# Output projection re-tiled: the w_out stream chunks, the PSUM accumulation units that consume them, and their place in the cross-attention step list

A Trainium2 kernel in Tile, reviewed for correctness before it was run.

## The reference

~~~python
import math
import jax, jax.numpy as jnp
from jax import lax
import numpy as np
D_MODEL = 1024
BATCH = 1
SEQ = 512
DEPTH = 1
HEAD_DIM = 64
FOX_HEADS = 8
FOX_WIDTH = FOX_HEADS * HEAD_DIM
DIFF_HEADS = 4
DIFF_QK_WIDTH = DIFF_HEADS * 2 * HEAD_DIM
DIFF_V_DIM = 2 * HEAD_DIM
DIFF_V_WIDTH = DIFF_HEADS * DIFF_V_DIM
IN_WIDTH = 3 * FOX_WIDTH + FOX_HEADS + 2 * DIFF_QK_WIDTH + DIFF_V_WIDTH + 2 * D_MODEL
MEM_LEN = 256
CROSS_HEADS = 4
CROSS_WIDTH = CROSS_HEADS * HEAD_DIM
N_GROUPS = 4
EXPERTS_PER_GROUP = 8
N_EXPERTS = N_GROUPS * EXPERTS_PER_GROUP
TOP_K = 2
D_FF_EXPERT = 512
MOE_BLOCK = 256
Q_BLOCK = 128
ROPE_THETA = 10000.0
NORM_EPS = 1e-6
SUBLN_EPS = 1e-5
FGATE_BIAS_INIT = 3.0
kernel_name = 'hybrid_fox_diffattn_hmoe_block'
def _rms_norm(t, g, eps=NORM_EPS):
    tf = t.astype(jnp.float32)
    tf = tf * lax.rsqrt(jnp.mean(tf * tf, axis=-1, keepdims=True) + eps)
    return (tf * g.astype(jnp.float32)).astype(t.dtype)
def _split_heads(t, n):
    b, s, w = t.shape
    return t.reshape(b, s, n, w // n).transpose(0, 2, 1, 3)
def _merge_heads(t):
    b, h, s, d = t.shape
    return t.transpose(0, 2, 1, 3).reshape(b, s, h * d)
def _in_offsets():
    sizes = (FOX_WIDTH, FOX_WIDTH, FOX_WIDTH, FOX_HEADS, DIFF_QK_WIDTH, DIFF_QK_WIDTH,
             DIFF_V_WIDTH, D_MODEL, D_MODEL)
    return [int(o) for o in np.cumsum(sizes)[:-1]]
def _rope_tables(positions, dtype):
    half = HEAD_DIM // 2
    inv_freq = ROPE_THETA ** (-jnp.arange(half, dtype=jnp.float32) * 2.0 / HEAD_DIM)
    ang = positions.astype(jnp.float32)[..., None] * inv_freq
    cos = jnp.cos(ang)[:, :, None, None, :].astype(dtype)
    sin = jnp.sin(ang)[:, :, None, None, :].astype(dtype)
    return cos, sin
def _rope(t, cos, sin):
    half = t.shape[-1] // 2
    t1, t2 = t[..., :half], t[..., half:]
    return jnp.concatenate([t1 * cos - t2 * sin, t2 * cos + t1 * sin], axis=-1)
def _causal_mask(q0, q1):
    qpos = q0 + jnp.arange(q1 - q0)
    kpos = jnp.arange(q1)
    return qpos[:, None] >= kpos[None, :]
def _fox_attention(q, k, v, log_f):
    c = jnp.cumsum(log_f, axis=-1)
    scale = HEAD_DIM ** -0.5
    n_q = q.shape[2]
    outs = []
    for blk in range(n_q // Q_BLOCK):
        q0, q1 = blk * Q_BLOCK, (blk + 1) * Q_BLOCK
        s = jnp.einsum('bhqd,bhkd->bhqk', q[:, :, q0:q1], k[:, :, :q1]).astype(jnp.float32) * scale
        s = s + c[:, :, q0:q1, None] - c[:, :, None, :q1]
        s = jnp.where(_causal_mask(q0, q1), s, -jnp.inf)
        p = jax.nn.softmax(s, axis=-1).astype(v.dtype)
        outs.append(jnp.einsum('bhqk,bhkd->bhqd', p, v[:, :, :q1]))
    return jnp.concatenate(outs, axis=2)
def _diff_attention(q1, q2, k1, k2, v, lam):
    scale = HEAD_DIM ** -0.5
    n_q = q1.shape[2]
    outs = []
    for blk in range(n_q // Q_BLOCK):
        q0, qe = blk * Q_BLOCK, (blk + 1) * Q_BLOCK
        mask = _causal_mask(q0, qe)
        s1 = jnp.einsum('bhqd,bhkd->bhqk', q1[:, :, q0:qe], k1[:, :, :qe]).astype(jnp.float32) * scale
        s2 = jnp.einsum('bhqd,bhkd->bhqk', q2[:, :, q0:qe], k2[:, :, :qe]).astype(jnp.float32) * scale
        p1 = jax.nn.softmax(jnp.where(mask, s1, -jnp.inf), axis=-1)
        p2 = jax.nn.softmax(jnp.where(mask, s2, -jnp.inf), axis=-1)
        a = (p1 - lam * p2).astype(v.dtype)
        outs.append(jnp.einsum('bhqk,bhkd->bhqd', a, v[:, :, :qe]))
    return jnp.concatenate(outs, axis=2)
def _cross_attention(hx, hm, w_q, w_kv, w_o):
    b, m = hm.shape[0], hm.shape[1]
    q = _split_heads(hx @ w_q, CROSS_HEADS)
    kv = (hm @ w_kv).reshape(b, m, 2, CROSS_HEADS, HEAD_DIM)
    k = kv[:, :, 0].transpose(0, 2, 1, 3)
    v = kv[:, :, 1].transpose(0, 2, 1, 3)
    s = jnp.einsum('bhsd,bhmd->bhsm', q, k).astype(jnp.float32) * HEAD_DIM ** -0.5
    p = jax.nn.softmax(s, axis=-1).astype(v.dtype)
    return _merge_heads(jnp.einsum('bhsm,bhmd->bhsd', p, v)) @ w_o
def _routed_experts(t, expert_ids, gate_w, w_gate, w_up, w_down):
    n_tok, d = t.shape
    n_assign = n_tok * TOP_K
    flat_e = expert_ids.reshape(n_assign).astype(jnp.int32)
    flat_tok = jnp.arange(n_assign, dtype=jnp.int32) // TOP_K
    flat_w = gate_w.reshape(n_assign)
    order = jnp.argsort(flat_e)
    e_sorted = flat_e[order]
    counts = jnp.zeros((N_EXPERTS,), jnp.int32).at[flat_e].add(1)
    padded = (counts + MOE_BLOCK - 1) // MOE_BLOCK * MOE_BLOCK
    pad_end = jnp.cumsum(padded)
    pad_start = pad_end - padded
    seg_start = jnp.cumsum(counts) - counts
    dest = pad_start[e_sorted] + jnp.arange(n_assign, dtype=jnp.int32) - seg_start[e_sorted]
    n_blocks = -(-n_assign // MOE_BLOCK) + N_EXPERTS
    n_rows = n_blocks * MOE_BLOCK
    row_tok = jnp.full((n_rows,), n_tok, jnp.int32).at[dest].set(flat_tok[order])
    row_w = jnp.zeros((n_rows,), t.dtype).at[dest].set(flat_w[order])
    block_start = jnp.arange(n_blocks, dtype=jnp.int32) * MOE_BLOCK
    block_expert = jnp.minimum(jnp.searchsorted(pad_end, block_start, side='right'), N_EXPERTS - 1)
    t_pad = jnp.concatenate([t, jnp.zeros((1, d), t.dtype)], axis=0)
    xs = t_pad[row_tok].reshape(n_blocks, MOE_BLOCK, d)
    def expert_block(args):
        xb, e = args
        hb = jax.nn.silu(xb @ w_gate[e]) * (xb @ w_up[e])
        return hb @ w_down[e]
    ys = lax.map(expert_block, (xs, block_expert)).reshape(n_rows, d)
    out = jnp.zeros((n_tok + 1, d), t.dtype).at[row_tok].add(ys * row_w[:, None])
    return out[:n_tok]
def _hier_moe(t, w_group, b_group, w_expert, b_expert, w_gate, w_up, w_down):
    n_tok = t.shape[0]
    group_logits = (t @ w_group + b_group).astype(jnp.float32)
    group_prob = jax.nn.softmax(group_logits, axis=-1)
    g_sel = jnp.argmax(group_logits, axis=-1)
    g_w = jnp.take_along_axis(group_prob, g_sel[:, None], axis=-1)
    exp_logits = (t @ w_expert + b_expert).astype(jnp.float32).reshape(n_tok, N_GROUPS, EXPERTS_PER_GROUP)
    sel_logits = jnp.take_along_axis(exp_logits, g_sel[:, None, None], axis=1)[:, 0]
    top_vals, top_idx = lax.top_k(sel_logits, TOP_K)
    weights = jax.nn.softmax(top_vals, axis=-1) * g_w
    expert_ids = g_sel[:, None].astype(jnp.int32) * EXPERTS_PER_GROUP + top_idx.astype(jnp.int32)
    return _routed_experts(t, expert_ids, weights.astype(t.dtype), w_gate, w_up, w_down)
def setup_inputs(seed: int = 0) -> dict:
    key = jax.random.key(seed)
    ks = jax.random.split(key, 32)
    f32 = jnp.float32
    L = DEPTH
    def nrm(k, shape, fan_in):
        return jax.random.normal(k, shape, f32) * fan_in ** -0.5
    def gain(k, shape):
        return 1.0 + 0.02 * jax.random.normal(k, shape, f32)
    return {
        'x': jax.random.normal(ks[0], (BATCH, SEQ, D_MODEL), f32),
        'mem': jax.random.normal(ks[1], (BATCH, MEM_LEN, D_MODEL), f32),
        'positions': jnp.broadcast_to(jnp.arange(SEQ, dtype=jnp.int32), (BATCH, SEQ)),
        'g_mix': gain(ks[2], (L, D_MODEL)),
        'w_in': nrm(ks[3], (L, D_MODEL, IN_WIDTH), D_MODEL),
        'b_fgate': FGATE_BIAS_INIT + 0.1 * jax.random.normal(ks[4], (L, FOX_HEADS), f32),
        'w_branch_a': nrm(ks[5], (L, FOX_WIDTH, D_MODEL), FOX_WIDTH),
        'w_branch_b': nrm(ks[6], (L, DIFF_V_WIDTH, D_MODEL), DIFF_V_WIDTH),
        'w_out': nrm(ks[7], (L, D_MODEL, D_MODEL), D_MODEL),
        'lambda_q1': 0.1 * jax.random.normal(ks[8], (L, HEAD_DIM), f32),
        'lambda_k1': 0.1 * jax.random.normal(ks[9], (L, HEAD_DIM), f32),
        'lambda_q2': 0.1 * jax.random.normal(ks[10], (L, HEAD_DIM), f32),
        'lambda_k2': 0.1 * jax.random.normal(ks[11], (L, HEAD_DIM), f32),
        'g_diff_sub': gain(ks[12], (L, DIFF_V_DIM)),
        'g_cross': gain(ks[13], (L, D_MODEL)),
        'g_mem': gain(ks[14], (L, D_MODEL)),
        'w_cq': nrm(ks[15], (L, D_MODEL, CROSS_WIDTH), D_MODEL),
        'w_ckv': nrm(ks[16], (L, D_MODEL, 2 * CROSS_WIDTH), D_MODEL),
        'w_co': nrm(ks[17], (L, CROSS_WIDTH, D_MODEL), CROSS_WIDTH),
        'g_ffn': gain(ks[18], (L, D_MODEL)),
        'w_group': nrm(ks[19], (L, D_MODEL, N_GROUPS), D_MODEL),
        'b_group': 0.01 * jax.random.normal(ks[20], (L, N_GROUPS), f32),
        'w_expert': nrm(ks[21], (L, D_MODEL, N_EXPERTS), D_MODEL),
        'b_expert': 0.01 * jax.random.normal(ks[22], (L, N_EXPERTS), f32),
        'w_exp_gate': nrm(ks[23], (L, N_EXPERTS, D_MODEL, D_FF_EXPERT), D_MODEL),
        'w_exp_up': nrm(ks[24], (L, N_EXPERTS, D_MODEL, D_FF_EXPERT), D_MODEL),
        'w_exp_down': nrm(ks[25], (L, N_EXPERTS, D_FF_EXPERT, D_MODEL), D_FF_EXPERT),
        'g_final': gain(ks[26], (D_MODEL,)),
    }
def reference(x, mem, positions, g_mix, w_in, b_fgate, w_branch_a, w_branch_b, w_out,
              lambda_q1, lambda_k1, lambda_q2, lambda_k2, g_diff_sub, g_cross, g_mem,
              w_cq, w_ckv, w_co, g_ffn, w_group, b_group, w_expert, b_expert,
              w_exp_gate, w_exp_up, w_exp_down, g_final):
    b, s, d = x.shape
    cos, sin = _rope_tables(positions, x.dtype)
    offsets = _in_offsets()
    for l in range(DEPTH):
        lambda_init = 0.8 - 0.6 * math.exp(-0.3 * l)
        h = _rms_norm(x, g_mix[l])
        fq, fk, fv, f_logit, dq, dk, dv, gate_a, gate_b = jnp.split(h @ w_in[l], offsets, axis=-1)
        log_f = jax.nn.log_sigmoid((f_logit + b_fgate[l]).astype(jnp.float32)).transpose(0, 2, 1)
        y_a = _fox_attention(_split_heads(fq, FOX_HEADS), _split_heads(fk, FOX_HEADS),
                             _split_heads(fv, FOX_HEADS), log_f)
        y_a = _merge_heads(y_a)
        dq = _rope(dq.reshape(b, s, DIFF_HEADS, 2, HEAD_DIM), cos, sin)
        dk = _rope(dk.reshape(b, s, DIFF_HEADS, 2, HEAD_DIM), cos, sin)
        lam = (jnp.exp(jnp.sum(lambda_q1[l].astype(jnp.float32) * lambda_k1[l].astype(jnp.float32)))
               - jnp.exp(jnp.sum(lambda_q2[l].astype(jnp.float32) * lambda_k2[l].astype(jnp.float32)))
               + lambda_init)
        y_b = _diff_attention(dq[:, :, :, 0].transpose(0, 2, 1, 3), dq[:, :, :, 1].transpose(0, 2, 1, 3),
                              dk[:, :, :, 0].transpose(0, 2, 1, 3), dk[:, :, :, 1].transpose(0, 2, 1, 3),
                              _split_heads(dv, DIFF_HEADS), lam)
        y_b = _merge_heads(_rms_norm(y_b, g_diff_sub[l], SUBLN_EPS) * (1.0 - lambda_init))
        merged = (jax.nn.sigmoid(gate_a) * (y_a @ w_branch_a[l])
                  + jax.nn.sigmoid(gate_b) * (y_b @ w_branch_b[l]))
        x = x + merged @ w_out[l]
        x = x + _cross_attention(_rms_norm(x, g_cross[l]), _rms_norm(mem, g_mem[l]),
                                 w_cq[l], w_ckv[l], w_co[l])
        hm = _rms_norm(x, g_ffn[l]).reshape(b * s, d)
        x = x + _hier_moe(hm, w_group[l], b_group[l], w_expert[l], b_expert[l],
                          w_exp_gate[l], w_exp_up[l], w_exp_down[l]).reshape(b, s, d)
    return _rms_norm(x, g_final)
_drawn_inputs = setup_inputs
def setup_inputs(seed=0):
    import zlib
    import numpy as np
    out = dict(_drawn_inputs(seed))
    spreads = {}
    factors = {'lambda_k1': 8.0,
     'lambda_q2': 8.0,
     'g_diff_sub': 2.8,
     'g_cross': 8.0,
     'g_mem': 5.702,
     'b_group': 24.784,
     'b_expert': 50.448,
     'g_final': 7.822,
     'g_ffn': 8.0}
    for name, (base, spread) in spreads.items():
        noise = np.random.default_rng([zlib.crc32(name.encode()), seed]).standard_normal(out[name].shape)
        drawn = base * np.exp(spread * noise) if base else spread * noise
        out[name] = __import__('jax').numpy.asarray(drawn.astype(out[name].dtype))
    for name, factor in factors.items():
        out[name] = (out[name] * factor).astype(out[name].dtype)
    return out
~~~

## The kernel before

This version passed the check below.

Parts that the change does not touch are left out, as marked.

~~~python
import math
from contextlib import ExitStack
from fractions import Fraction
import concourse.bass as bass
import concourse.tile as tile
from concourse import mybir
from concourse.bass import ds
from concourse._compat import with_exitstack
F32 = mybir.dt.float32
F32R = mybir.dt.float32r
BF = mybir.dt.bfloat16
I32 = mybir.dt.int32
AF = mybir.ActivationFunctionType
OP = mybir.AluOpType
AX = mybir.AxisListType
P = 128
D = 1024
S = 512
NT = S // P
KD = D // P
MEM = 256
NE = 32
CAP = 64
QUAD = 4
NEG = -1.0e30
NPG = 18
NLD = 3
NPG2 = 4
RING = 15
EARLY = {10: "Z", 11: "Y"}
FF = 512
# ... lines 32 to 40 left out
):
    nc = tc.nc
    V, A, PE, G = nc.vector, nc.scalar, nc.tensor, nc.gpsimd
    cp = ctx.enter_context(tc.tile_pool(name="cp", bufs=1))
    pgp = ctx.enter_context(tc.tile_pool(name="pgp", bufs=NPG))
    ps = ctx.enter_context(tc.tile_pool(name="ps", bufs=1, space=bass.MemoryType.PSUM))
    ctx.enter_context(tc.manual_schedule())
    wstack, cstack = ExitStack(), ExitStack()
    c2 = cstack.enter_context(tc.tile_pool(name="c2", bufs=1, side="right"))
    c1 = wstack.enter_context(tc.tile_pool(name="c1", bufs=1))
    wk = wstack.enter_context(tc.tile_pool(name="wk", bufs=2))
    def page(shape, dt, name):
        return pgp.tile(list(shape), dt, name=name, tag="pg")
    bufs = {"w": 7, "pt": 5, "xn": 3, "tiny": 32, "ld": NLD}
    def work(shape, dt, name, tag="w"):
        return wk.tile(list(shape), dt, name=name, tag=tag, bufs=bufs[tag])
# ... lines 57 to 62 left out
    def bank(name, tag):
        return ps.tile([P, 512], F32, name=name, tag=tag, bufs={"a": 2, "s": 4, "y": 2}[tag])
# ... lines 65 to 68 left out
    X = [page([P, 2, D], F32, f"x{i}") for i in range(2)]
    def xt(t):
        return X[t // 2][:, t % 2]
    def gvec(src, name, tag="xn"):
# ... lines 73 to 76 left out
    for j in range(2):
        nc.sync.dma_start(xt(0)[:, 512 * j:512 * j + 512], xv[:, 0, 512 * j:512 * j + 512])
    gb = gvec(g_mix, "gb_mix")
    class Stream:
        def __init__(self):
            self.spec, self.raw, self.hl = [], {}, {}
            self.loaded = self.done = self.next = 0
            self.lazy = False
# ... lines 85 to 89 left out
        def load(self, upto):
            while self.loaded < min(upto, 2 * len(self.spec), self.done + self.ahead.get(self.loaded // 2, NLD)):
                i, j = divmod(self.loaded, 2)
                src, k, n = self.spec[i]
                sl = slice(j * k // 2, (j + 1) * k // 2)
# ... lines 95 to 105 left out
        def split(self, upto):
            while self.done < min(upto, 2 * len(self.spec)):
                i, j = divmod(self.done, 2)
                self.load(self.done + 1)
                _, k, n = self.spec[i]
                if j == 0:
                    self.hl[i] = [self.new.get((i, u), page)([P, k, n], F32R, f"w{u}{i}") for u in "hl"]
                hi, lo = self.hl[i]
                sl = slice(j * k // 2, (j + 1) * k // 2)
                split(hi[:, sl], lo[:, sl], self.raw[self.done], G if self.done in self.pool else V)
                self.done += 1
                self.load(self.done + 4)
        def use(self, i, j=0):
            self.split(2 * i + 1 + j)
            self.next = 2 * i + 3 + j
            if not self.lazy:
                self.more()
            return self.hl[i]
        def more(self):
            self.split(self.next)
    def split(hi, lo, src, E=V):
        A.activation(hi, src, AF.Copy)
        E.tensor_tensor(lo, src, hi.bitcast(F32), op=OP.subtract)
    W = Stream()
# ... lines 130 to 145 left out
    W.load(1)
    nc.sync.dma_start(xt(1), xv[:, 1])
    W.load(2)
    for t in range(2, NT):
        nc.sync.dma_start(xt(t), xv[:, t])
    jp = c1.tile([P, P], F32, name="jp")
    G.iota(jp, pattern=[[1, P]], base=0, channel_multiplier=-1, allow_small_or_imprecise_dtypes=True)
    identf = cp.tile([P, P], F32, name="identf")
    V.tensor_scalar(identf, jp, 0.0, None, op0=OP.is_equal)
    epsd = cp.tile([P, 1], F32, name="epsd")
    G.memset(epsd, 1e-6)
    onesf = c1.tile([P, P], F32, name="onesf")
    G.memset(onesf, 1.0)
    onesb = c2.tile([P, P], BF, name="onesb")
    G.memset(onesb, 1.0)
    lg_r = c1.tile([P, KD, 8], F32, name="lg_r")
    def small(src, shape, apl, name, dt=F32):
        t = c1.tile(shape, dt, name=name)
# ... lines 164 to 168 left out
    lamv = c1.tile([P, 4, 64], F32, name="lamv")
# ... lines 170 to 173 left out
    gcc = c1.tile([P, KD], F32, name="gcc")
    nc.gpsimd.dma_start(gcc, g_cross[0].rearrange("(k p) -> p k", p=P))
    gfc = cp.tile([P, KD], F32, name="gfc")
    nc.gpsimd.dma_start(gfc, g_ffn[0].rearrange("(k p) -> p k", p=P))
    gfn = cp.tile([P, KD], F32, name="gfn")
    nc.gpsimd.dma_start(gfn, g_final.rearrange("(k p) -> p k", p=P))
    wr = c2.tile([P, KD, 36], F32, name="wr")
    nc.gpsimd.dma_start(wr[:, :, 0:4], w_group[0].rearrange("(k p) n -> p k n", p=P))
    nc.gpsimd.dma_start(wr[:, :, 4:36], w_expert[0].rearrange("(k p) n -> p k n", p=P))
    br = c2.tile([P, 36], F32, name="br")
# ... lines 184 to 240 left out
    def t4(dst, src, n=4):
        for j in range(n):
            PE.transpose(dst[:, j * P:(j + 1) * P], src[:, j * P:(j + 1) * P], identf)
    def mm3(o, lh, ll, rh, rl, first, last):
        PE.matmul(o, lh, rh, start=first, stop=False)
        PE.matmul(o, lh, rl, start=False, stop=False)
        PE.matmul(o, ll, rh, start=False, stop=last)
    def gemm(o, nk, lh, ll, rh, rl, mid=None):
        for k in range(nk):
            if mid is not None and 2 * k == nk:
                mid()
            mm3(o, lh(k), ll(k), rh(k), rl(k), k == 0, k == nk - 1)
    HH = [page([P, 4, S], F32R, f"hh{q}") for q in range(2)]
    HL = [page([P, 4, S], F32R, f"hl{q}") for q in range(2)]
# ... lines 255 to 257 left out
    def nat_unit(chunk, t, dst, d0, name, nt=1, mid=None):
        wh, wl = W.use(chunk, t // 2)
        o = bank(f"{name}p{t}", "a")
        for i in range(nt):
            sl = slice((t + i) * P, (t + i + 1) * P)
            gemm(o[:, 256 * i:256 * i + 256], KD, lambda k: hk(HH, k, sl), lambda k: hk(HL, k, sl),
                 lambda k: wh[:, k, :], lambda k: wl[:, k, :], mid)
        return lambda: A.activation(dst[:, t:t + nt, d0:d0 + 256],
                                    o[:, 0:256 * nt].rearrange("p (t d) -> p t d", d=256), AF.Copy)
    def t_unit(chunk, j, evac, name):
        wh, wl = W.use(chunk, j)
        o = bank(f"{name}p{j}", "a")
        sl = slice(j * P, (j + 1) * P)
        gemm(o, KD, lambda k: wh[:, k, sl], lambda k: wl[:, k, sl], lambda k: hk(HH, k), lambda k: hk(HL, k))
        return lambda: evac(j, o)
    xn = [rms(xt(0), gb, "nx0", 2)]
    def h_trans(t):
        pts = []
# ... lines 276 to 284 left out
    def h_next(t):
        pts = h_trans(t)
        r = rms_stat(xt(t + 1), f"nx{t + 1}") if t + 1 < NT else None
        h_split(t, pts)
        if r is not None:
            xn.append(rms(xt(t + 1), gb, f"nx{t + 1}", r=r))
    warm = bank("warm", "a")
    for i in range(14):
# ... lines 293 to 295 left out
    h_split(0, pts)
    xn.append(rms(xt(1), gb, "nx1"))
    W.split(2)
    W.lazy = True
# ... lines 300 to 307 left out
    lg = c1.tile([P, KD, 16], F32R, name="lg")
# ... lines 309 to 317 left out
    def fox_unit(c, w, j):
        if c not in fqk:
            fqk[c] = [page([P, 2, 2, S], F32R, f"fqk{c}{u}") for u in "hl"]
        h, l = (t[:, w, j] for t in fqk[c])
        sc = 0.125 if w == 0 else 1.0
# ... lines 323 to 344 left out
    trif = c1.tile([P, P], F32, name="trif")
    V.tensor_scalar(trif, jp, 0.0, None, op0=OP.is_ge)
    identb = c1.tile([P, P], BF, name="identb")
    V.tensor_scalar(identb, jp, 0.0, None, op0=OP.is_equal)
    maskb = c1.tile([P, P], BF, name="maskb")
    V.tensor_scalar(maskb, jp, 0.0, NEG, op0=OP.is_gt, op1=OP.mult)
    ltb = c2.tile([P, P], BF, name="ltb")
    V.tensor_scalar(ltb, jp, 0.0, None, op0=OP.is_ge)
    cT = big("cT", (64, S), F32R)
    jm = c1.tile([64, 8], F32, name="jm")
    G.iota(jm, pattern=[[-1, 8]], base=0, channel_multiplier=1, allow_small_or_imprecise_dtypes=True)
    jm2 = c1.tile([64, 8], F32, name="jm2")
    V.tensor_scalar(jm2, jm, 0.0, -1.0, op0=OP.is_equal, op1=OP.mult)
    V.tensor_scalar(jm, jm, 32.0, -1.0, op0=OP.is_equal, op1=OP.mult)
    sel8 = c1.tile([64, 8], F32R, name="sel8")
# ... lines 360 to 367 left out
    cq = c1.tile([P, NT, 8], F32, name="cq")
# ... lines 369 to 384 left out
    def rotary_angles():
# ... lines 386 to 393 left out
        MAGIC = 1.5 * 2.0 ** 23
# ... lines 395 to 398 left out
        G.tensor_scalar(k, k, -MAGIC, None, op0=OP.add)
        kh, kp = scratch(1), scratch(2)
        G.tensor_scalar(kh, k, 1024 * MAGIC, None, op0=OP.add)
        G.tensor_scalar(kh, kh, -1024 * MAGIC, None, op0=OP.add)
        G.tensor_tensor(k, k, kh, op=OP.subtract)
        rest = turn
        for i in range(4):
            p = cut(float(rest), 11 if i < 3 else 24)
            rest -= Fraction(p)
            for part in (kh, k):
                G.tensor_scalar(kp, part, p, None, op0=OP.mult)
                G.tensor_tensor(ang, ang, kp, op=OP.subtract)
# ... lines 411 to 442 left out
    lam = c1.tile([P, 1], F32, name="lam")
    gs8 = c1.tile([P, 1], F32, name="gs8")
# ... lines 445 to 455 left out
    YAH = page([P, 4, S], F32R, "yah")
    YAL = page([P, 4, S], F32R, "yal")
# ... lines 458 to 528 left out
    swp = c1.tile([P, P], F32R, name="swp")
# ... lines 530 to 534 left out
    def rope_unit(g, w, j):
        if g not in dqk:
            dqk[g] = [page([P, 2, 2, S], F32R, f"dqk{g}{u}") for u in "hl"]
        h, l = (t[:, w, j] for t in dqk[g])
        nm = f"r{g}{w}{j}"
# ... lines 540 to 553 left out
    YB = {}
# ... lines 555 to 639 left out
    M = {}
# ... lines 641 to 665 left out
    def kv_unit(i, j):
        if "k" not in M:
            M["k"] = page([P, 4, MEM], F32R, "kch")
            M["v"] = c2.tile([P, 2, MEM], F32, name="cv")
        wh, wl = W.use(c_kv[i], j)
        o = bank(f"kv{i}{j}", "a")[:, 0:256]
        sl = slice(j * P, (j + 1) * P)
        if i == 0:
            gemm(o, KD, lambda k: wh[:, k, sl], lambda k: wl[:, k, sl], lambda k: M["h"][:, k, :],
                 lambda k: M["l"][:, k, :])
        else:
            gemm(o, KD, lambda k: M["h"][:, k, sl], lambda k: M["l"][:, k, sl], lambda k: wh[:, k, :],
                 lambda k: wl[:, k, :])
        if i == 0:
            return lambda: split(M["k"][:, j], M["k"][:, 2 + j], o)
# ... lines 681 to 694 left out
    GT = {}
    def gate_unit(br_, c, j):
        key = (br_, c // 2)
        if key not in GT:
            GT[key] = page([P, 4, S], F32, f"g{br_}{c // 2}")
        d = GT[key][:, 2 * (c % 2) + j]
        return t_unit((c_ga, c_gb)[br_][c], j, lambda j, o: A.activation(d, o, AF.Tanh, scale=0.5), f"w{br_}{c}")
    MH, ML = {}, {}
    def branch_unit(br_, c, j):
        wh, wl = W.use((c_wa, c_wb)[br_][c], j // 2)
        YH, YL = (YAH, YAL) if br_ == 0 else (YB["h"], YB["l"])
        o = bank(f"br{br_}{c}{j}", "a")
        sl = slice(j * P, (j + 1) * P)
        gemm(o, 4, lambda k: wh[:, k, sl], lambda k: wl[:, k, sl], lambda k: YH[:, k, :], lambda k: YL[:, k, :])
        def evac():
            ga = GT[br_, c][:, j]
            V.scalar_tensor_tensor(ga, ga, 1.0, o, op0=OP.add, op1=OP.mult)
            if br_ == 0:
                return
            if not MH:
                for i in range(2):
                    MH[i] = page([P, KD, S // 2], F32R, f"mh{i}")
                    ML[i] = page([P, KD, S // 2], F32R, f"ml{i}")
            V.tensor_tensor(ga, ga, GT[0, c][:, j], op=OP.add)
            for i in range(2):
                sl = slice(i * S // 2, (i + 1) * S // 2)
                A.activation(MH[i][:, 4 * c + j], ga[:, sl], AF.Copy, scale=0.5)
                V.scalar_tensor_tensor(ML[i][:, 4 * c + j], ga[:, sl], 0.5, MH[i][:, 4 * c + j].bitcast(F32),
                                       op0=OP.mult, op1=OP.subtract)
        return evac
    units = []
    dv = None
    def u_fv1():
        for t in range(0, NT, 2):
            units.append(lambda t=t: nat_unit(c_fv[1], t, fv, 256, "fv1", 2))
    def u_dv(c):
        for t in range(0, NT, 2):
            units.append(lambda t=t: nat_unit(c_dv[c], t, dv, 256 * c, f"dv{c}", 2))
    u_fv1()
    for w in range(2):
        for j in range(2):
            units.append(lambda w=w, j=j: fox_unit(1, w, j))
    for w in range(2):
        for j in range(2):
            units.append(lambda w=w, j=j: rope_unit(0, w, j))
    u_dv(0)
    for w in range(2):
        for j in range(2):
            units.append(lambda w=w, j=j: rope_unit(1, w, j))
    u_dv(1)
    for br_ in range(2):
        for c in range(4):
            for j in range(2):
                if (br_, c) == (1, 3):
                    units.append(lambda j=j: mem_trans(j))
                units.append(lambda br_=br_, c=c, j=j: gate_unit(br_, c, j))
            if (br_, c) == (0, 3):
                units.append(lambda: mem_load())
            if (br_, c) == (1, 0):
                units.append(lambda: mem_stat())
            if (br_, c) in ((1, 1), (1, 2)):
                units.append(lambda c=c: mem_norm(c - 1))
            if (br_, c) == (1, 3):
                for i in range(2):
                    for j in range(2):
                        units.append(lambda i=i, j=j: kv_unit(i, j))
            if c % 2 == 1:
                for j in range(4):
                    units.append(lambda br_=br_, c=c, j=j: branch_unit(br_, c // 2, j))
    wov = w_out[0].rearrange("(k p) n -> p k n", p=P)
    c_wo = [W.add(wov[:, :, 256 * c:256 * c + 256], KD, 256) for c in range(4)]
    c_cq = W.add(w_cq[0].rearrange("(k p) n -> p k n", p=P), KD, 256)
    W.scale[c_cq] = gcc
    c_co = W.add(w_co[0].rearrange("(k p) n -> p k n", p=P), 2, D)
    W.ahead = {c_wo[2]: 4, c_wo[3]: 3, c_cq: 2, c_co: 2}
    W.land = dict.fromkeys(W.ahead)
    units.reverse()
    its = [Fox(pr, b) for pr in range(4) for b in range(NT)] + [Diff(g, b) for g in range(2) for b in range(NT)]
    def unit():
        ev = None
        while ev is None:
            ev = units.pop()()
        return ev
    prev = fin = done = rows = None
    W.lazy = True
    Fox(0, 0).prep()
    for n, it in enumerate(its):
        it.scores()
        it.soft()
        while late:
            late.pop(0)()
        fe = rows() if rows is not None else None
        ev = unit()
        if fe is not None:
            fe()
        fin2 = prev.av() if prev is not None else None
        if n == 1:
            swap_matrix()
        if n == 2:
            rotary_angles()
        if n == 3:
            rotary_tables()
        if n == 4:
            lam_calc()
        if n == 5:
            rotary_spread()
        if n == 7:
            dv = page([P, NT, 512], F32, "dv")
        it.combine()
        if fin is not None and isinstance(done, Diff):
            done.scale()
        W.more()
        if isinstance(it, Diff):
            ev()
            while late:
                late.pop(0)()
            ev = unit()
            W.more()
        it.trans()
        if isinstance(it, Diff):
            it.copy()
            ev()
        else:
            ev()
            it.copy()
        rows = fin
        if isinstance(it, Fox) and it.b == NT - 1 and it.pr < 3:
            Fox(it.pr + 1, 0).prep()
        if n == 15:
            YB["h"] = page([P, 4, S], F32R, "ybh")
            YB["l"] = page([P, 4, S], F32R, "ybl")
        done, prev, fin = prev, it, fin2
    W.lazy = False
    fe = rows()
    ev = unit()
    fe()
    fin2 = prev.av()
    ev()
    ev = unit()
    ev()
    ev = unit()
    prev.scale()
    fe = fin2()
    ev()
    fe()
    while units:
        unit()()
        if len(units) == 4:
            X = [page([P, 2, D], F32, f"xr{i}") for i in range(2)]
            for i in range(2):
                nc.sync.dma_start(X[i], xv[:, 2 * i:2 * i + 2])
        if len(units) < 4:
            W.split(2 * c_wo[1] + 2 - len(units))
    A.preload_act_table_set("natural_log_exp_and_others")
    wstack.close()
    pg2 = ctx.enter_context(tc.tile_pool(name="pg2", reuse_waits="tile", bufs=NPG2))
    gq = ctx.enter_context(tc.tile_pool(name="gq", reuse_waits="tile", bufs=1))
    wk = wstack.enter_context(tc.tile_pool(name="wk2", reuse_waits="tile", bufs=2))
    bufs = {"w": 1, "tiny": 32, "q": 2, "qt": 1, "y": 1, "hT": 2, "R": NT}
    def page2(shape, dt, name):
        return pg2.tile(list(shape), dt, name=name, tag="pg2")
    W.new[c_co, "h"] = page2
    def out_unit(t, c, *more):
        wh, wl = W.hl[c_wo[c]]
        o = {}
        for u in (t, *more):
            o[u] = bank(f"wop{c}{u}", "a")[:, 0:256]
            for k in range(KD - 1 if more else KD):
                out_part(o[u], u, wh, wl, k)
        for u in (t, *more):
            if more:
                out_part(o[u], u, wh, wl, KD - 1)
            xs = xt(u)[:, 256 * c:256 * c + 256]
            V.tensor_tensor(xs, o[u], xs, op=OP.add)
    def out_part(o, t, wh, wl, k):
        sl = slice(t % 2 * P, (t % 2 + 1) * P)
        mm3(o, MH[t // 2][:, k, sl], ML[t // 2][:, k, sl], wh[:, k, :], wl[:, k, :], k == 0, k == KD - 1)
    CX = {}
    def x_stat(t, name, pool=False):
        CX[name, t] = rms_stat(xt(t), f"{name}{t}", pool)
    def cross_trans(t):
        CX["h", t] = c = page2([P, 2, KD, P], F32R, f"chl{t}")
        pts = [bank(f"tc{t}{q}", "s") for q in range(2)]
        for q in range(2):
            t4(pts[q], xt(t)[:, q * 512:(q + 1) * 512])
        for q in range(2):
            split(c[:, 0, 4 * q:4 * q + 4], c[:, 1, 4 * q:4 * q + 4], pts[q].rearrange("p (a b) -> p a b", b=P))
    def cross_q(t):
        c = CX["h", t]
        wh, wl = W.hl[c_cq]
        o = bank(f"cq{t}", "a")[:, 0:256]
        gemm(o, KD, lambda k: c[:, 0, k], lambda k: c[:, 1, k], lambda k: wh[:, k, :], lambda k: wl[:, k, :])
        CX["q", t] = q = work([P, 256], F32, f"cqn{t}", "q")
        A.activation(q, o, AF.Copy, scale=CX["nc", t])
    def cross_qt(t):
        pt = bank(f"cqt{t}", "s")
        t4(pt, CX["q", t], 2)
        CX["qt", t] = q = work([P, 2, 2, P], F32R, f"cqT{t}", "qt")
        split(q[:, 0], q[:, 1], pt[:, 0:256].rearrange("p (a b) -> p a b", b=P))
    def cross_scores(t):
        CX["s", t] = banks = [bank(f"cs{t}{i}", "s") for i in range(2)]
        q, k = CX["qt", t], M["k"]
        for m in range(2):
            for u, w in ((0, 0), (0, 1), (1, 0)):
                for i in range(2):
                    r = slice(64 * i, 64 * i + 64)
                    PE.matmul(banks[i][:, m * MEM:(m + 1) * MEM], q[r, u, m], k[r, 2 * w + m], start=(m + u + w == 0),
                              stop=(u == 1), skip_group_check=True)
    def cross_soft(t):
        mx = tiny([P, 4], f"cmx{t}")
        CX["l", t] = ls = tiny([P, 4], f"cls{t}")
        CX["pp", t] = pp = page2([P, 2, 2, S], F32, f"cp{t}")
        CX["p", t] = p = [pp[:, 0, i].rearrange("p (m k) -> p m k", m=2) for i in range(2)]
        for i in range(2):
            b = CX["s", t][i]
            V.tensor_reduce(mx[:, 2 * i:2 * i + 2], b.rearrange("p (m k) -> p m k", m=2), axis=AX.X, op=OP.max,
                            negate=True)
            for m in range(2):
                A.activation(p[i][:, m, :], b[:, m * MEM:(m + 1) * MEM], AF.Exp, bias=mx[:, 2 * i + m:2 * i + m + 1],
                             accum_out=ls[:, 2 * i + m:2 * i + m + 1])
    def cross_scale(t):
        ri = tiny([P, 4], f"cri{t}")
        V.reciprocal(ri, CX["l", t])
        for i in range(2):
            p = CX["p", t][i]
            for m in range(2):
                V.tensor_scalar(p[:, m], p[:, m], ri[:, 2 * i + m:2 * i + m + 1], None, op0=OP.mult)
    def cross_ptrans(t):
        CX["pt", t] = r = []
        for i in range(2):
            b = bank(f"cpt{t}{i}", "s")
            t4(b, CX["p", t][i].rearrange("p m k -> p (m k)"))
            w = CX["pp", t][:, 1, i]
            (V.tensor_copy if i == 0 else A.copy)(w, b)
            r.append(w)
    def cross_av(t):
        yo = bank(f"cy{t}", "y")
        for m in range(2):
            for j in range(2):
                for i in range(2):
                    h = 2 * m + i
                    PE.matmul(yo[64 * i:64 * i + 64, m * P:m * P + P], M["v"][:, j, h * 64:h * 64 + 64],
                              CX["pt", t][i][:, (2 * m + j) * P:(2 * m + j + 1) * P], start=(m + j == 0), stop=(j == 1),
                              skip_group_check=True)
        CX["yT", t] = y = work([P, 2, 2, P], F32R, f"cyT{t}", "y")
        split(y[:, 0], y[:, 1], yo[:, 0:256].rearrange("p (a b) -> p a b", b=P))
    def cross_out(t):
        wh, wl = W.hl[c_co]
        y = CX["yT", t]
        for c in range(2):
            o = bank(f"co{t}{c}", "a")
            sl = slice(512 * c, 512 * c + 512)
            gemm(o, 2, lambda k: y[:, 0, k], lambda k: y[:, 1, k], lambda k: wh[:, k, sl], lambda k: wl[:, k, sl])
            xs = xt(t)[:, sl]
            V.tensor_tensor(xs, o, xs, op=OP.add)
    L = cp.tile([P, NT, 36], F32, name="L")
    def ffn_split(t):
        if t % 2 == 0:
            for u in "hl":
                CX[u, t // 2] = page([P, 2, D], F32R, f"hn{u}{t // 2}")
        h, l = CX["h", t // 2][:, t % 2], CX["l", t // 2][:, t % 2]
        r = CX["nf", t]
        A.activation(h, xt(t), AF.Copy, scale=r)
        V.scalar_tensor_tensor(l, xt(t), r, h.bitcast(F32), op0=OP.mult, op1=OP.subtract)
    def ffn_stat(t):
        x_stat(t, "nf", True)
    def x_trans(t):
        CX["hT", t] = hT = work([P, KD, P], F32, f"hT{t}", "hT")
        for q in range(2):
            pt = bank(f"tr{t}{q}", "s")
            t4(pt, xt(t)[:, q * 512:(q + 1) * 512])
            (V.tensor_copy if q == 0 else A.copy)(hT[:, 4 * q:4 * q + 4].rearrange("p a b -> p (a b)"), pt)
    def router(t):
# ... lines 968 to 978 left out
    def iota(shape, pattern, base, mult, name, pool=cp):
        t = pool.tile(shape, F32, name=name)
# ... lines 981 to 986 left out
    ge64 = c2.tile([P, 1], F32, name="ge64")
    G.tensor_scalar(ge64, slot_p, 64.5, -64.0, op0=OP.is_gt, op1=OP.mult)
    G.tensor_tensor(slot_p, slot_p, ge64, op=OP.add)
    identr = cp.tile([NE, NE], BF, name="identr")
    G.tensor_copy(identr, identf[0:NE, 0:NE])
    Mb = c2.tile([P, NT, NE], BF, name="Mb")
    Wh = [cp.tile([P, NT, NE], F32, name=f"Wh{i}") for i in range(2)]
    mm_ = cp.tile([P, NT, 3], F32, name="mm_")
    def route(t):
        R = work([P, 4, NE + 4], F32, f"R{t}", "R")
# ... lines 997 to 1028 left out
        if t not in routes:
            routes[t] = route(t)
        routes[t].pop(0)()
    rk = cp.tile([P, NT, NE], F32, name="rk")
    GQ, XG = {}, {}
    def ranks(t):
        if t == 0:
            CX["pr"] = bank("pr", "y")
        for u in range(t + 1):
            PE.matmul(CX["pr"][:, t * NE:(t + 1) * NE], ltb if u == t else onesb, Mb[:, u], start=(t == 0),
                      stop=(u == t), skip_group_check=True)
        V.tensor_tensor(rk[:, t], CX["pr"][:, t * NE:(t + 1) * NE], Mb[:, t], op=OP.mult)
    def onehot(q, t):
        if t == 0:
            GQ[q] = gq.tile([P, NT, QUAD, CAP], F32R, name="G", tag="G")
        V.tensor_tensor(GQ[q][:, t], rk[:, t, QUAD * q:QUAD * q + QUAD, None].to_broadcast([P, QUAD, CAP]),
                        slot_f[:, None, :].to_broadcast([P, QUAD, CAP]), op=OP.is_equal)
    def gather(q, kb, t, o, first):
        for u in "hl":
            PE.matmul(o, CX[u, t // 2][:, t % 2, kb * P:(kb + 1) * P], GQ[q][:, t].rearrange("p e s -> p (e s)"),
                      start=(first and u == "h"), stop=(t == NT - 1 and u == "l"), skip_group_check=True)
    def gather0(t, i):
        if t == 0 and i == 0:
            CX["g0"] = [bank(f"ga{i}", "s") for i in range(4)]
        o = CX["g0"][i].rearrange("p (j s) -> p j s", j=2)
        for j in range(2):
            gather(0, 2 * i + j, t, o[:, j], t + j == 0)
    class Experts:
        def __init__(self):
            self.pages, self.pool, self.next = {}, {}, 0
            self.early = {}
        def fetch(self, new, e, i):
            if i < 4:
                t, w = new([P, 2, 2, FF], F32, f"gu{i}"), w_gu
            else:
                t, w, i = new([P, 2, 2, FF], F32, f"dn{i}"), w_dn, i - 4
            src = w[e, i] if isinstance(e, int) else w[ds(e, 1), i].rearrange("o p n -> (o p) n")
            nc.sync.dma_start(t.rearrange("p a b f -> p (a b f)"), src)
            return t
        def load(self, new):
            while self.next in EARLY:
                self.next += 1
            if self.next < 6 * NE:
                self.pool[self.next] = new
                self.one(self.next, new)
                self.next += 1
        def one(self, n, new):
            p, r = divmod(n, 12)
            a, i = (r // 4, r % 4) if r < 8 else (r % 2, 4 + (r - 8) // 2)
            if n < 6 * NE - 4:
                self.pages[2 * p + a, i] = self.fetch(new, 2 * p + a, i)
                return
            self.pages[2 * p + a, i] = new([P, 2, 2, FF], F32, f"dn{i}")
            if n < 6 * NE - 1:
                return
            es = (2 * p, 2 * p + 1)
            for j in range(2):
                for i in (4, 5):
                    for k in (slice(0, 1), slice(1, 2)) if (j, i) == (1, 5) else (slice(0, 2),):
                        for e in es:
                            src = w_dn[e, i - 4].rearrange("p (j k f) -> p j k f", j=2, k=2)
                            nc.sync.dma_start(self.pages[e, i][:, j, k], src[:, j, k])
        def used(self, *ns):
            for n in ns:
                if n != max(EARLY):
                    self.load(self.pool[n])
    EX = Experts()
    for c in range(4):
        W.use(c_wo[c], 1)
        if c == 0:
            out_unit(0, c, 1)
        else:
            out_unit(0, c)
            out_unit(1, c)
    W.split(2 * c_cq + 2)
    for step in """T0 N0 U20 Q0 U21 K0 T1 N1 U30 U22 W Q1 S0 M0 K1 U23 U31 N2 T2 S1 P0 Q2 M1 U32 A0 U33 K2 T3 O0 N3 S2
        M2 Q3 P1 X0 K3 F0 A1 S3 M3 P2 R0 O1 L0 P3 F1 z0.0 A2 X1 z0.1 A3 O2 z0.2 z0.3 R1 O3 L1 z0.4 z0.5 z1.0
        E E E E H0 z0.6 H1 z1.1 z1.2 F3 X2 z0.7 z0.8 z1.3 z1.4 z0.9 z0.10 z1.5 z0.11 z1.6 z1.7 z0.12 z0.13 F2 z1.8
        R2 X3 L2 r0 z1.9 o0 H2 z2.0 z1.10 z1.11 z2.1 z1.12 z2.2 z2.3 z2.4 z1.13 R3 g0.0 z2.5 z2.6 r1 L3 z2.7
        z2.8 g0.1 z3.0 z2.9 o1 z2.10 z3.1 g0.3 z2.11 H3 z3.2 z2.12 z2.13 g0.2 g1.3 z3.3 r2 z3.4 g1.0 g1.1
        z3.5 z3.6 o2 z3.7 z3.8 z3.9 g1.2 z3.10 z3.11 g2.0 z3.12 z3.13 g2.1 g2.3 r3 g2.2 o3""".split():
        f, t = step[0], int(step[1]) if len(step) > 1 else 0
        if f == "U":
            out_unit(t, int(step[2]))
        elif f == "E":
            EX.load(page)
        elif f == "W":
            W.split(2 * c_co + 2)
        elif f == "z":
            route_step(t)
        elif f == "g":
            gather0(t, int(step[3]))
        elif f == "M":
            cross_soft(t)
            cross_scale(t)
        else:
            {"N": lambda t: x_stat(t, "nc"), "F": ffn_stat, "r": ranks, "o": lambda t: onehot(0, t), "X": x_trans, "T": cross_trans, "Q": cross_q, "K": cross_qt, "S": cross_scores, "P": cross_ptrans,
             "A": cross_av, "O": cross_out, "H": ffn_split, "R": router,
             "L": router_t}[f](t)
    for n in range(len(EX.pool), RING):
        EX.load(page2 if 10 <= n < 10 + NPG2 else page)
    pr = CX["pr"]
    for u in range(NT):
        PE.matmul(pr[:, NT * NE:NT * NE + NE], onesb, Mb[:, u], start=False, stop=(u == NT - 1),
                  skip_group_check=True)
    whl = cp.tile([P, NT, NE, 2], F32R, name="whl")
    cnti = cp.tile([1, NE + 1], I32, name="cnti")
    wstack.close()
    cstack.close()
    mk = ctx.enter_context(tc.tile_pool(name="mk", reuse_waits="tile", bufs=2))
    def mt(shape, name, dt=F32, bufs=2):
        return mk.tile(list(shape), dt, name=name, tag=name, bufs=bufs)
    for n, tag in EARLY.items():
        EX.pool[n] = lambda shape, dt, name, tag=tag: mt(shape, tag, dt, 1)
        EX.one(n, EX.pool[n])
    def weights():
        ge = mt([P, NT, 4], "ge", bufs=1)
        V.tensor_tensor(ge, L[:, :, 0:4], mm_[:, :, 2:3].to_broadcast([P, NT, 4]), op=OP.subtract)
        A.activation(ge, ge, AF.Exp)
        gw = mt([P, NT], "gw", bufs=1)
        V.tensor_reduce(gw, ge, axis=AX.X, op=OP.add)
        ex = mt([P, NT], "ex", bufs=1)
        V.tensor_tensor(ex, mm_[:, :, 1], mm_[:, :, 0], op=OP.subtract)
        A.activation(ex, ex, AF.Exp)
        V.scalar_tensor_tensor(gw, ex, 1.0, gw, op0=OP.add, op1=OP.mult)
        V.reciprocal(gw, gw)
        V.tensor_tensor(ex, gw, ex, op=OP.mult)
        for o, w in zip(Wh, (gw, ex)):
            V.tensor_tensor(o, o, w[:, :, None].to_broadcast([P, NT, NE]), op=OP.mult)
        V.tensor_tensor(Wh[0], Wh[0], Wh[1], op=OP.add)
        split(whl[:, :, :, 0], whl[:, :, :, 1], Wh[0])
        cnt = mt([1, NE + 1], "cnt", F32, 1)
        V.tensor_copy(cnt[:, 0:NE], pr[0:1, NT * NE:NT * NE + NE])
        V.tensor_reduce(cnt[:, NE:NE + 1], pr[0:1, NT * NE:NT * NE + NE], axis=AX.X, op=OP.max)
        V.tensor_copy(cnti, cnt)
    WS = {}
    mA = mt([P, 5, 256], "A", F32, 1)
    def gather_out(q, kb, o):
        if kb == 0:
            XG[q] = XG[q - 1] if q else page([P, KD, QUAD * CAP], F32, "xg")
        A.activation(XG[q][:, kb], o, AF.Copy, scale=gfc[:, kb:kb + 1])
    def gather_all(q, kb):
        o = bank(f"ga{kb}", "s")[:, 0:QUAD * CAP]
        for t in range(NT):
            gather(q, kb, t, o, t == 0)
        gather_out(q, kb, o)
    def slot_weights(q):
        o = bank("ws", "s")
        for i in range(2):
            for t in range(NT):
                PE.matmul(o[:, 4 * i:4 * i + 4], GQ[q][:, t, 2 * i:2 * i + 2].rearrange("p e s -> p (e s)"),
# ... lines 1180 to 1208 left out
    def down_out(y, ws, rows, y2=None, js=(0, 1)):
# ... lines 1210 to 1214 left out
        return yh[rows], yl[rows]
    at = xt
    def combine(y, oh, t):
        banks = [bank(f"cb{j}", "s") for j in range(2)]
# ... lines 1219 to 1221 left out
        for j in range(2):
            sl = slice(512 * j, 512 * j + 512)
            xs = at(t)[:, sl]
            V.tensor_tensor(xs, banks[j], xs, op=OP.add)
    rkT = mA[0:NE, 3].bitcast(BF)
    def slots_t(p):
# ... lines 1228 to 1239 left out
    def overflow():
        spare = NPG2 - sum(EX.pool[n] is page2 for n in range(6 * NE - 8, 6 * NE))
        mreg = nc.values_load(cnti[0:1, NE:NE + 1], min_val=0, max_val=S)
        with tc.If(mreg > CAP):
            with tc.For_i(0, NE, 1) as e:
                ce = nc.values_load(cnti[0:1, ds(e, 1)], min_val=0, max_val=S)
                with tc.If(ce > CAP):
# ... lines 1247 to 1255 left out
                    for c in range(1, S // CAP):
                        with tc.If(ce > c * CAP):
# ... lines 1258 to 1262 left out
                            for kb in range(KD):
                                o = bank("gao", "s")[:, 0:CAP]
                                for t in range(NT):
                                    for u in "hl":
                                        PE.matmul(o, CX[u, t // 2][:, t % 2, kb * P:(kb + 1) * P], g[:, t],
                                                  start=(t == 0 and u == "h"), stop=(t == NT - 1 and u == "l"))
# ... lines 1269 to 1302 left out
    def gain_rows():
# ... lines 1304 to 1308 left out
        gfin.append(gq.tile([P, D], F32, name="gfin", tag="G"))
# ... lines 1310 to 1314 left out
    for p in range(NE // 2):
        q, qi = divmod(p, 2)
        more = q + 1 < NE // QUAD
        final = not more and qi == 1
        h = []
        for a in range(2):
# ... lines 1321 to 1332 left out
            h.append(silu_mul(gu, mA[:, 4 * a], mA[:, 4 * a]))
            if a == 0 and more and qi == 0 and p > 0:
                for t in range(NT):
                    onehot(q + 1, t)
# ... lines 1337 to 1341 left out
        if p == 0:
            slot_weights(0)
            for t in range(NT):
                onehot(1, t)
        late = more and qi == 1
        for t in range(NT):
            if late:
# ... lines 1349 to 1378 left out
    def half_sum(t):
        b = bank(f"cl{t}", "sass"[t])
        rows(b, t, 0, True)
        xs = at(t)[:, 0:512]
        V.tensor_tensor(xs, b, xs, op=OP.add)
    def half_stat(t):
        xs = at(t)[:, 0:512]
        if t < NT // 2:
            A.activation(junk, xs, AF.Square, accum_out=st[:, t, 0:1])
        else:
            V.tensor_tensor_reduce(junk2, xs, xs, 1.0, 0.0, OP.mult, OP.add, st[:, t, 0:1])
        G.tensor_scalar(st[:, t, 2:3], st[:, t, 0:1], 1.0 / D, 1e-6, op0=OP.mult, op1=OP.add)
    def half_gain(t):
        xs = at(t)[:, 0:512]
        G.tensor_tensor(xs, xs, gfin[0][:, 0:512], op=OP.mult)
    def last(t):
        if t == NT - 1:
# ... lines 1396 to 1401 left out
    def factor(t):
        s1, q, _, r0, v, w, r = (st[:, t, i:i + 1] for i in range(1, 8))
        E = V if t in (0, NT - 1) else G
# ... lines 1405 to 1446 left out
_INV_FREQ = (
# ... lines 1448 to 1456 left out
_INS = ['x', 'mem', 'positions', 'g_mix', 'w_in', 'b_fgate', 'w_branch_a', 'w_branch_b', 'w_out', 'lambda_q1', 'lambda_k1', 'lambda_q2', 'lambda_k2', 'g_diff_sub', 'g_cross', 'g_mem', 'w_cq', 'w_ckv', 'w_co', 'g_ffn', 'w_group', 'b_group', 'w_expert', 'b_expert', 'g_final']
_OUTS = [((1, 512, 1024), 'float32')]
def kernel(**inputs):
# ... lines 1460 to 1471 left out
    for name in _INS + ['inv_freq', 'w_gu', 'w_dn']:
        a = _np.ascontiguousarray(given[name])
        arrays[f"in_{name}_dram"] = a
        args.append(nc.dram_tensor(f"in_{name}_dram", a.shape, _mybir.dt.from_np(a.dtype), kind="ExternalInput").ap())
    for i, (shape, dtype) in enumerate(_OUTS):
        dt = _mybir.dt.from_np(_np.dtype(dtype))
        args.append(nc.dram_tensor(f"out_{i}_dram", shape, dt, kind="ExternalOutput").ap())
# ... lines 1479 to 1484 left out
~~~

## The change

The output projection now streams w_out as four blocks of four K-chunks by 512 columns, where it used eight K-chunks by 256 columns. Each accumulation fills a whole PSUM bank, so there are fewer, wider matmuls and residual adds. A row tile's accumulator stays open across the two K-halves and is added into x once the second half is in. Row tiles 0 and 1 are opened together so that the tensor engine has work while weights are still being split. The step list is reordered.

~~~diff
--- before.py
+++ after.py
@@ -761,9 +761,9 @@
             if c % 2 == 1:
                 for j in range(4):
                     units.append(lambda br_=br_, c=c, j=j: branch_unit(br_, c // 2, j))
     wov = w_out[0].rearrange("(k p) n -> p k n", p=P)
-    c_wo = [W.add(wov[:, :, 256 * c:256 * c + 256], KD, 256) for c in range(4)]
+    c_wo = [W.add(wov[:, 4 * kh:4 * kh + 4, 512 * c:512 * c + 512], 4, 512) for c in range(2) for kh in range(2)]
     c_cq = W.add(w_cq[0].rearrange("(k p) n -> p k n", p=P), KD, 256)
     W.scale[c_cq] = gcc
     c_co = W.add(w_co[0].rearrange("(k p) n -> p k n", p=P), 2, D)
     W.ahead = {c_wo[2]: 4, c_wo[3]: 3, c_cq: 2, c_co: 2}
@@ -853,23 +853,33 @@
     bufs = {"w": 1, "tiny": 32, "q": 2, "qt": 1, "y": 1, "hT": 2, "R": NT}
     def page2(shape, dt, name):
         return pg2.tile(list(shape), dt, name=name, tag="pg2")
     W.new[c_co, "h"] = page2
-    def out_unit(t, c, *more):
-        wh, wl = W.hl[c_wo[c]]
-        o = {}
-        for u in (t, *more):
-            o[u] = bank(f"wop{c}{u}", "a")[:, 0:256]
-            for k in range(KD - 1 if more else KD):
-                out_part(o[u], u, wh, wl, k)
-        for u in (t, *more):
-            if more:
-                out_part(o[u], u, wh, wl, KD - 1)
-            xs = xt(u)[:, 256 * c:256 * c + 256]
-            V.tensor_tensor(xs, o[u], xs, op=OP.add)
-    def out_part(o, t, wh, wl, k):
+    OB = {}
+    def out_unit(t, c, kh):
+        if kh == 0:
+            OB[t] = bank(f"wop{c}{t}", "a")
+        wh, wl = W.hl[c_wo[2 * c + kh]]
+        for k in range(4):
+            out_part(t, kh, k, wh, wl)
+        if kh == 1:
+            out_add(t, c)
+    def out_part(t, kh, k, wh, wl):
         sl = slice(t % 2 * P, (t % 2 + 1) * P)
-        mm3(o, MH[t // 2][:, k, sl], ML[t // 2][:, k, sl], wh[:, k, :], wl[:, k, :], k == 0, k == KD - 1)
+        mm3(OB[t], MH[t // 2][:, 4 * kh + k, sl], ML[t // 2][:, 4 * kh + k, sl], wh[:, k, :], wl[:, k, :],
+            kh + k == 0, kh + k == 4)
+    def out_add(t, c):
+        xs = xt(t)[:, 512 * c:512 * c + 512]
+        V.tensor_tensor(xs, OB[t], xs, op=OP.add)
+    def out_first():
+        for t in range(2):
+            OB[t] = bank(f"wop0{t}", "a")
+            for kh in range(2):
+                for k in range(4 - kh):
+                    out_part(t, kh, k, *W.hl[c_wo[kh]])
+        for t in range(2):
+            out_part(t, 1, 3, *W.hl[c_wo[1]])
+            out_add(t, 0)
     CX = {}
     def x_stat(t, name, pool=False):
         CX[name, t] = rms_stat(xt(t), f"{name}{t}", pool)
     def cross_trans(t):
@@ -1092,25 +1102,25 @@
             for n in ns:
                 if n != max(EARLY):
                     self.load(self.pool[n])
     EX = Experts()
-    for c in range(4):
-        W.use(c_wo[c], 1)
-        if c == 0:
-            out_unit(0, c, 1)
-        else:
-            out_unit(0, c)
-            out_unit(1, c)
+    for i in range(4):
+        W.use(c_wo[i], 1)
+        if i == 1:
+            out_first()
+        if i > 1:
+            out_unit(0, 1, i - 2)
+            out_unit(1, 1, i - 2)
     W.split(2 * c_cq + 2)
-    for step in """T0 N0 U20 Q0 U21 K0 T1 N1 U30 U22 W Q1 S0 M0 K1 U23 U31 N2 T2 S1 P0 Q2 M1 U32 A0 U33 K2 T3 O0 N3 S2
+    for step in """T0 N0 U20 Q0 U21 K0 T1 N1 U30 W Q1 U31 S0 M0 K1 U22 U23 N2 T2 S1 P0 Q2 M1 U32 A0 U33 K2 T3 O0 N3 S2
         M2 Q3 P1 X0 K3 F0 A1 S3 M3 P2 R0 O1 L0 P3 F1 z0.0 A2 X1 z0.1 A3 O2 z0.2 z0.3 R1 O3 L1 z0.4 z0.5 z1.0
         E E E E H0 z0.6 H1 z1.1 z1.2 F3 X2 z0.7 z0.8 z1.3 z1.4 z0.9 z0.10 z1.5 z0.11 z1.6 z1.7 z0.12 z0.13 F2 z1.8
         R2 X3 L2 r0 z1.9 o0 H2 z2.0 z1.10 z1.11 z2.1 z1.12 z2.2 z2.3 z2.4 z1.13 R3 g0.0 z2.5 z2.6 r1 L3 z2.7
         z2.8 g0.1 z3.0 z2.9 o1 z2.10 z3.1 g0.3 z2.11 H3 z3.2 z2.12 z2.13 g0.2 g1.3 z3.3 r2 z3.4 g1.0 g1.1
         z3.5 z3.6 o2 z3.7 z3.8 z3.9 g1.2 z3.10 z3.11 g2.0 z3.12 z3.13 g2.1 g2.3 r3 g2.2 o3""".split():
         f, t = step[0], int(step[1]) if len(step) > 1 else 0
         if f == "U":
-            out_unit(t, int(step[2]))
+            out_unit(t, *divmod(int(step[2]), 2))
         elif f == "E":
             EX.load(page)
         elif f == "W":
             W.split(2 * c_co + 2)
~~~

## The check

The check is the build for the chip, then a run in the instruction-level simulator with its race detector on. The run must end, and the outputs must be finite and agree with the reference within bounds. The ways it can end:

A. it passes
B. a data race: two accesses to the same memory (SBUF, PSUM or DRAM) that nothing orders, a PSUM bank conflict among them
C. a semaphore race: a wait that different increments can meet, or an increment or clear that is not ordered with a wait and can change what the wait sees
D. deadlock or hang: instructions wait on each other for ever, whether the build finds the cycle, the simulator stops, or the run times out
E. NaN or inf turns up in an output or on the way
F. wrong values: finite, but they differ from the reference by more than the check allows
G. a read of memory that was never written or still holds another tile's data, or an access out of bounds
H. the build refuses the kernel: no space, an operand or instruction that the hardware rules do not allow, or a check of the builder such as low-precision accumulation
I. the chip stops the program with an error

## The review, before the run

**Chunk layout.** `c_wo` is built `for c in range(2) for kh in range(2)`, so its index is `2 * c + kh`. `out_unit` reads `W.hl[c_wo[2 * c + kh]]`, and `out_first` reads `c_wo[kh]` for c = 0. The weight rows are `4 * kh + k`, and the left operand uses `MH[t // 2][:, 4 * kh + k, sl]`. `branch_unit` fills that same index as `4 * c + j`. The indices agree.

**Shapes and space.** A block is 4 x 512 fp32, or 8 KiB per partition, the same as 8 x 256. A half is 2 x 512, the same 4 KiB. The `branch_unit` chunks already have four K-chunks and 512 columns, so the stream has handled this shape. The landing path for chunks in `W.ahead` is not shown, but it already serves 8 x 256 and 2 x 1024.

**Accumulation flags.** `kh + k == 0` holds only for (0,0), and `kh + k == 4` holds only for (1,3), because k stops at 3. In `out_first`, `range(4 - kh)` gives four parts and then three. Part (1,3) follows, so each tile gets all eight K-chunks. The output is 512 fp32 columns, exactly one 2 KiB bank, which is the per-matmul limit in the Trainium skill's "PSUM — Partial Sum Buffer". The first matmul writes the whole width, so no unwritten column is read. Any matmul that falls between the two halves goes to another bank, so its start cannot clear an open group.

**PSUM slots, tag "a", two banks.** This place deserves the least trust, because groups now stay open across other work.
- `out_first` holds two banks and both are added out before i = 2.
- At i = 2 `out_unit(0,1,0)` and `out_unit(1,1,0)` hold two. Only `W.use(c_wo[3], 1)` comes before both close, and it takes no bank in the code shown.
- U20 opens one, Q0 takes the second, and U21 closes the first.
- U30 opens one, W takes none, Q1 takes the second, and U31 closes.
- U22 and U23 are adjacent.
- Between U32 and U33 lies only A0, which uses tag "y". O0, which needs two "a" banks, comes after U33.

The count never exceeds two. Every slot wait points at an earlier instruction.

**Weight readiness.** Before the loop, the `len(units) < 4` splits end at `2 * c_wo[1] + 2`, so blocks 0 and 1 are complete. `use(c_wo[1], 1)` then splits block 2, `use(c_wo[2], 1)` splits block 3, and `use(c_wo[3], 1)` splits `c_cq`. `out_first` at i = 1 reads blocks 0 and 1 only. No half is read before its split.

**Page slots.** Page allocations keep their order. Block 2's split now comes before the first output units instead of after them. Those units free no page, because `c_wo[0]` lives to U30 and `MH`/`ML` live longer than the first units. `mh0`/`ml0` still die after the `c_cq` split, as before. Blocks 0 to 3 still end at U30, U31, U32 and U33. W needs a page for the low half of `c_co` and still follows U30. The `page2` order is unchanged: chl0, chl1, c_co, cp0, chl2.

**Residual and its readers.** `out_add` updates `xt(t)` in two halves of 512 columns. T0/N0 and T1/N1 come after the loop. For tile 2, U20 to U23 all precede N2 and T2. For tile 3, U33 precedes T3 and N3. N1 precedes Q1, S0 precedes K1 (the single "qt" buffer), and M0 follows S0.

**Ordering.** All accesses go through pool tiles, so the PE-to-VectorE bank handoff is tracked. The next write to a bank waits for the add's release.

**Numerics.** Each output element sums the same 24 products-by-chunk in the same order as before. The router therefore sees the same x.

**Leftovers.** In the code shown, the only callers of `out_unit` are the loop and the "U" step. The latter passes `*divmod(int(step[2]), 2)`, which is (c, kh).

Chances: A 93%, B 1%, C 0.5%, D 2%, E 0.5%, F 1%, G 1%, H 1%, I 0%.

Forecast: A

## The result

The version passed the check. It also gave the right result on a Trainium2 chip.

## An earlier try

An earlier version of this change deadlocked:

~~~text
DeadlockException: Deadlock detected!
Tile cq1_4186 (needed by I-4187, InstMatmult from kernel.py::245) is waiting for a slot of tag 'a' of pool 'ps' (bufs=2); all of that tag's slots are held by wop03_4154, wop12_4167.
If the tiles on a line above must be live at the same time, raise bufs= for their tag or give some of them another tag.
  line 1489, in kernel: with _tile.TileContext(nc) as tc:
~~~

From that version to this one:

~~~diff
--- before.py
+++ after.py
@@ -1105,19 +1105,19 @@
     EX = Experts()
     for i in range(4):
         W.use(c_wo[i], 1)
         if i == 1:
             out_first()
         if i > 1:
             out_unit(0, 1, i - 2)
             out_unit(1, 1, i - 2)
     W.split(2 * c_cq + 2)
-    for step in """T0 N0 U20 Q0 U21 K0 T1 N1 U30 U22 W Q1 S0 M0 K1 U23 U31 N2 T2 S1 P0 Q2 M1 U32 A0 U33 K2 T3 O0 N3 S2
+    for step in """T0 N0 U20 Q0 U21 K0 T1 N1 U30 W Q1 U31 S0 M0 K1 U22 U23 N2 T2 S1 P0 Q2 M1 U32 A0 U33 K2 T3 O0 N3 S2
         M2 Q3 P1 X0 K3 F0 A1 S3 M3 P2 R0 O1 L0 P3 F1 z0.0 A2 X1 z0.1 A3 O2 z0.2 z0.3 R1 O3 L1 z0.4 z0.5 z1.0
         E E E E H0 z0.6 H1 z1.1 z1.2 F3 X2 z0.7 z0.8 z1.3 z1.4 z0.9 z0.10 z1.5 z0.11 z1.6 z1.7 z0.12 z0.13 F2 z1.8
         R2 X3 L2 r0 z1.9 o0 H2 z2.0 z1.10 z1.11 z2.1 z1.12 z2.2 z2.3 z2.4 z1.13 R3 g0.0 z2.5 z2.6 r1 L3 z2.7
         z2.8 g0.1 z3.0 z2.9 o1 z2.10 z3.1 g0.3 z2.11 H3 z3.2 z2.12 z2.13 g0.2 g1.3 z3.3 r2 z3.4 g1.0 g1.1
         z3.5 z3.6 o2 z3.7 z3.8 z3.9 g1.2 z3.10 z3.11 g2.0 z3.12 z3.13 g2.1 g2.3 r3 g2.2 o3""".split():
         f, t = step[0], int(step[1]) if len(step) > 1 else 0
         if f == "U":
             out_unit(t, *divmod(int(step[2]), 2))
         elif f == "E":
~~~

## Which parts matter

Each of these was run through the same check:

- the change without its part at lines 765 to 765 (from `c_wo = [W.add(wov[:, :, 256 * c:256 * c + 256], KD, 256) for c in rang`) of the kernel before: was refused by the build ("AssertionError: matmul output free dimension mismatch: expected 256 (rhs free dimension), but got 512 /   line 1109, in tile_hybrid_block: out_first() /   line 878, in out_first: out_part(t, kh, k, *W.hl[c_wo[kh]])")

## Why

**Bank slots of tag "a".** `bank` gives this tag two slots: `bufs={"a": 2, "s": 4, "y": 2}[tag]`. In the kernel before, each `out_unit` call opened its banks and added them out before it returned. Now a call with kh = 0 opens `OB[t]`, and the bank is released only after the add in the kh = 1 call. The order of the step list therefore now also decides whether two slots suffice.

The earlier try decides this. It kept the old order `U30 U22 W Q1 S0 M0 K1 U23 U31`. In code order:
- U30 is (t 3, c 0, kh 0) and opens `wop03`.
- U22 is (t 2, c 1, kh 0) and opens `wop12`.
- Q1 then asks for `cq1`.
- U23 finishes and adds `wop12`.
- U31 finishes and adds `wop03`.

The two holders come before the waiter, and the work that would release them comes after it. On the tensor engine those closing matmuls stand behind the matmul that waits, so nothing can free a slot. The build said so: tile `cq1_4186` waits while the slots "are held by wop03_4154, wop12_4167".

The new order is `U30 W Q1 U31 S0 M0 K1 U22 U23`. At Q1 only `wop03` is open, so `cq1` takes the second slot. U31 reuses its open bank, and U22 and U23 are neighbours. The other open spans also hold at most two slots:
- U20 with Q0 inside, closed by U21.
- U32 with only A0 inside, which uses tag "y", closed by U33.
- The two tiles of `out_first`.
- The pair opened at i = 2 and closed at i = 3.

**Width of the weight block.** `OB[t]` is a whole bank of 512 columns, and the moving operand is `wh[:, k, :]`. The run without the `c_wo` line kept blocks 256 wide and was refused: "expected 256 (rhs free dimension), but got 512". The builder thus catches a mismatch of width.

**Row and column indices.** `c_wo` is listed with c outside and kh inside, and it is read as `c_wo[2 * c + kh]`. The left operand uses `4 * kh + k`. Swapping the two loops would keep every shape and would pair the wrong rows and columns, which gives wrong values (not run).

**Accumulation flags.** `kh + k == 0` is true only at (0,0) and `kh + k == 4` only at (1,3), since k is at most 3. A start at `k == 0` alone would also fire at the second K-half. By the Trainium skill's "PSUM — Partial Sum Buffer", that clears the bank's written bits and overwrites, so the first half of the sum would be lost (not run). Matmuls that run between the halves write other banks, so their starts leave an open group alone.

**Weights ready before use.** `out_first` reads blocks 0 and 1, and it runs at i = 1 after `W.use(c_wo[1], 1)`. That call also splits block 2 ahead.

**Residual.** U20 to U23 stand before N2 and T2, and U33 stands before T3 and N3, so statistics and transposes read finished rows of x.

**Not settled.** No run separates `out_first` from plain `out_unit` calls, so its gain is not shown. Nothing shown times either version. The stream's landing code is left out above, so its fit to the new blocks rests on the passing check and the right result on the chip.

## On a chip

This version also gave the right result on a Trainium2 chip. In general a pass in the simulator leaves open whether the real written bits match its model, and the Trainium skill's "PSUM — Partial Sum Buffer" says a wrong clear raises no error on the chip and only a comparison with a reference finds it. Speed is left open too; nothing shown measures it.

## The review in hindsight

The forecast of A was right. The deciding step was the slot count under "PSUM slots, tag "a", two banks", which the review named as the place deserving the least trust "because groups now stay open across other work". Walking the step list, it found "U30 opens one, W takes none, Q1 takes the second, and U31 closes" and "U22 and U23 are adjacent", so the count never passed two. The earlier try failed at exactly that stretch of the list: with U22 ahead of Q1, the same count gives three.

The check of widths was borne out as well. The review said the output is 512 columns and the block 4 x 512, and the run with the old blocks was refused because their 256 columns did not match the output's 512.

The review did not say which neighbouring order would break the count. That leaves its margin unstated, but it is not an error. No step of the review is contradicted by the runs.

## What to carry to other kernels

When an accumulation that used to open and close within one call is split over two, its PSUM bank stays held across everything placed between them. Walk the issue order again and count the open tiles of each tag against its `bufs`, including tiles of other routines that share the tag. An order that was safe for self-contained calls can deadlock unchanged, as the earlier try did; here, moving U31 ahead of U22 and placing U23 next to U22 removed the deadlock without more banks, although Q1 still opens a bank between U30 and U31.
